# A change to a kernel

A Trainium2 kernel in raw Bass. Each change is traced through the code before it is run; then its result is given, and at the end why.

## The inputs

From the reference program:

~~~python
D_MODEL = 1024
BATCH = 1
SEQ = 1024
DEPTH = 1
HEAD_DIM = 64
ATTN_WIDTH = 3 * D_MODEL // 4
N_ATTN_HEADS = ATTN_WIDTH // HEAD_DIM
CONV_WIDTH = D_MODEL - ATTN_WIDTH
MIX_WIDTH = ATTN_WIDTH + CONV_WIDTH
IN_WIDTH = 4 * ATTN_WIDTH + 4 * CONV_WIDTH
CONV_K = 3
DILATED_PATTERNS = ((128, 1), (512, 4), (2048, 16))
BLOCK = 128
ROPE_THETA = 10000.0
NORM_EPS = 1e-6
N_MEM = 256
EPS = 1e-6
MLSTM_HEADS = 4
MLSTM_HEAD_DIM = D_MODEL // MLSTM_HEADS
MLSTM_DIM = MLSTM_HEADS * MLSTM_HEAD_DIM
MLSTM_CHUNK = 128
CONV_WIDTH_2 = 4
SGU_GROUPS = 8
SGU_GROUP_DIM = D_MODEL // SGU_GROUPS
SGU_DIM = SGU_GROUPS * SGU_GROUP_DIM
SGU_CHUNK = 128
N_BRANCH = 2
IN_WIDTHS = (2 * MLSTM_DIM, MLSTM_DIM, MLSTM_DIM, MLSTM_HEADS, MLSTM_HEADS, SGU_DIM, SGU_DIM, N_BRANCH * D_MODEL)
IN_DIM = sum(IN_WIDTHS)
SPLIT_POINTS = tuple(int(s) for s in np.cumsum(IN_WIDTHS)[:-1])
XATTN_HEADS = 4
XATTN_HEAD_DIM = D_MODEL // XATTN_HEADS
XATTN_DIM = XATTN_HEADS * XATTN_HEAD_DIM
def setup_inputs(seed=0):
    out = dict(first_inputs(seed))
    for name, value in second_inputs(seed + 1).items():
        if name != "x":
            out[name + "_2"] = value
    return out
def setup_inputs(seed=0):
    import zlib
    import numpy as np
    out = dict(_drawn_inputs(seed))
    spreads = {}
    factors = {'norm_post_g': 4.059,
     'norm_mix_g_2': 3.753,
     'b_gate_2': 8.0,
     'conv_b_2': 49.031,
     'mh_norm_g_2': 6.629,
     'sgu_norm_g_2': 8.0,
     'b_s_2': 5.117,
     'norm_x_g_2': 8.0,
     'norm_mem_g_2': 8.0,
     'norm_moe_g_2': 3.042,
     'b_rg_2': 34.19,
     'b_re_2': 19.67,
     'norm_f_g_2': 7.917}
    for name, (base, spread) in spreads.items():
        noise = np.random.default_rng([zlib.crc32(name.encode()), seed]).standard_normal(out[name].shape)
        drawn = base * np.exp(spread * noise) if base else spread * noise
        out[name] = __import__('jax').numpy.asarray(drawn.astype(out[name].dtype))
    for name, factor in factors.items():
        out[name] = (out[name] * factor).astype(out[name].dtype)
    return out
~~~

## The kernel

This version passes the check below. Parts that the changes do not touch are left out, as marked.

~~~python
import math
from contextlib import ExitStack
import numpy as np
import concourse.bass as bass
from concourse import mybir
F32 = mybir.dt.float32
F32R = mybir.dt.float32r
I32 = mybir.dt.int32
U32 = mybir.dt.uint32
ALU = mybir.AluOpType
ACT = mybir.ActivationFunctionType
AX = mybir.AxisListType.X
P = 128
D = 1024
S = 1024
KC = D // P
NT = S // P
BANK = 512
EPS = 1e-6
NEG = -1e30
HD = 64
AW = 768
NH = AW // HD
# ... lines 24 to 26 left out
NMEM = 256
NE, NG, EPG, FF = 32, 4, 8, 512
NEXTRA = 2 * S // P
NBLK = NE + NEXTRA
NOWHERE = 8 * S
# ... lines 32 to 38 stand in the diff
    CONST_AT[_n] = _at
    _at += _w
CONST_W = _at
def shape_constants():
    c = {n: np.zeros((P, w), np.float32) for n, w in CONST_COLS.items()}
# ... lines 44 to 49 left out
    c["tokid"][:] = p[:, None] + P * np.arange(NT)[None, :]
    c["blk"][:] = P * np.arange(NBLK)[None, :]
    for h in range(MH):
        c["sel"][h, h * P:(h + 1) * P] = 1
# ... lines 54 to 61 stand in the diff
    return np.ascontiguousarray(np.concatenate([c[n] for n in CONST_COLS], axis=1).astype(np.float32))
class Tally:
    def __init__(self, nc, ctx, name):
        self.sem, self.n = ctx.enter_context(nc.semaphore(name)), 0
    def inc(self, ins, by=1):
# ... lines 67 to 69 left out
class Core:
    def __init__(self, nc, io, ctx):
        self.nc, self.io, self.ctx, self.in_use = nc, io, ctx, []
        self.small = ctx.enter_context(nc.sbuf_tensor("const_small", [P, CONST_AT["cos"]], F32))
        self.const_in, self.const_rest = (ctx.enter_context(nc.semaphore(n)) for n in ("const_in", "const_rest"))
# ... lines 75 to 77 left out
    def sem(self, name):
        self.in_use.append(self.nc.alloc_semaphore(name=name))
        return self.in_use[-1]
    def retire_semaphores(self, keep=()):
# ... lines 82 to 85 left out
    def const(self, name):
        return self.small[:, CONST_AT[name]:CONST_AT[name] + CONST_COLS[name]]
    def const_dram(self, name):
        return self.io["consts"][:, CONST_AT[name]:CONST_AT[name] + CONST_COLS[name]]
# ... lines 90 to 95 left out
class Split:
    def __init__(self, nc, stack, name, shape, side=None):
        self.hi = stack.enter_context(nc.sbuf_tensor(f"{name}_hi", shape, F32R, side=side))
        self.lo = stack.enter_context(nc.sbuf_tensor(f"{name}_lo", shape, F32R, side=side))
HEADS_OF_CHUNK = {"vo": 2, "g": 4}
class Weights:
    def __init__(self, c, stack, tag, sources, groups, R=12, pre=KC, first=None, side=None):
        nc, tag = c.nc, f"{tag}_w"
        self.c, self.tag, self.sources, self.groups, self.R, self.pre = c, tag, sources, groups, R, pre
# ... lines 105 to 111 left out
        self.done, self.freed = c.sem(f"{tag}_done"), c.sem(f"{tag}_freed")
        self.sems = self.raw_in + [self.hi_done, self.lo_done, self.chunk_used, self.done, self.freed]
# ... lines 114 to 117 left out
        self.first = {i: min((g for g, x in enumerate(groups) if x[0] == i), default=0) for i in range(len(sources))}
# ... lines 119 to 145 left out
    def load(self, sp, q0=0, q1=None):
        for q in range(q0, 2 * len(self.sources) if q1 is None else q1):
            pieces, w = self.sources[q // 2]
            if q >= 2:
                sp.wait_ge(self.lo_done, 4 * (q - 1))
            at, k0 = 0, KC // 2 * (q % 2)
            for src in pieces:
                wide = src.shape[-1]
                sp.dma_start(self.half(q, w)[:, :, at:at + wide], src[:, k0:k0 + KC // 2, :]
                             ).then_inc(self.raw_in[q % 2], 16)
                at += wide
    def round_hi(self, engine, emit, n):
# ... lines 158 to 160 left out
        if n >= self.R:
            i, k = divmod(n - self.R, KC)
            if n - self.R in self.by_heads:
                engine.wait_ge(self.done, self.by_heads[n - self.R] + 1)
# ... lines 165 to 186 left out
    def before(self, act, g):
        if g >= len(self.groups):
            return
        copy = lambda out, in_: self.c.nc.scalar.activation(out, in_, ACT.Copy)
        if g == 0:
            for n in range(self.pre, KC):
                self.round_hi(act, copy, n)
        for n in self.beside(g):
            self.round_hi(act, copy, n)
    def beside(self, g):
        i, kind = self.groups[g][0:2]
# ... lines 198 to 211 left out
def by_rows(w, a, b):
    return w.rearrange("(p k) n -> p k n", k=KC)[:, :, a:b]
# ... lines 214 to 231 left out
        i, kind, a, w, t = weights.groups[g]
# ... lines 233 to 241 left out
def matmul_groups(pe, weights, hT, ps, n_banks, span=None, begun=0):
# ... lines 243 to 245 left out
    for g in span or range(len(weights.groups)):
        i, kind, a, w, t = weights.groups[g]
# ... lines 248 to 268 left out
        ins.then_inc(weights.done, 1)
        yield g
def first_weights(c, stack):
    w = c.io["w_in"]
    qk_cols, v_at, g_at, c_at = 2 * AW, 2 * AW, 3 * AW, 4 * AW
    sources, groups, at = [], [], {}
    at["memory"] = []
    for kind, n in (("k", 0), ("k", 1), ("v", 0), ("v", 1), ("vo", 0), ("vo", 1), ("g", 0), ("g", 1)):
        i, g0, per = len(sources), len(groups), BANK // P
        if kind in "kv":
# ... lines 279 to 287 left out
        at["memory"].append((kind, n, range(g0, len(groups))))
# ... lines 289 to 296 stand in the diff
        sources.append(([by_rows(w, v_at + a, v_at + a + wd)], wd))
    at["conv"] = len(groups)
    for j in range(CW // P):
        for half in range(2):
# ... lines 301 to 306 left out
        for sub in range(wd // P):
# ... lines 308 to 311 left out
    weights = Weights(c, stack, "p1", sources, groups, R=11, pre=0)
    weights.at = at
    return weights
class HeadBuffers:
    def __init__(self, c, stack):
# ... lines 317 to 319 left out
        first = stack.enter_context(nc.sbuf_tensor("att_qk_first", [P, 2, S], F32))
        self.logc = stack.enter_context(nc.sbuf_tensor("logc", [P, S], F32))[:, :]
        self.scales = stack.enter_context(nc.sbuf_tensor("att_scales", [P, 2, BANK], F32))
        self.v_rows = stack.enter_context(nc.sbuf_tensor("att_v", [P, 2, 2 * BANK], F32))
        self.v = self.v_rows[:, :, :].rearrange("p b (t d) -> p b t d", t=NT)
        self.qk = [first, None]
        self.logc_in = c.sem("logc_in")
        self.qk_in, self.v_in = [c.sem(f"att_qk_in{b}") for b in range(2)], [c.sem(f"att_v_in{b}") for b in range(2)]
    def extend(self, c, stack):
        self.qk[1] = stack.enter_context(c.nc.sbuf_tensor("att_qk", [P, 2, S], F32))
    def load_qk(self, engine, hp, q_dram, k_dram):
        b = hp % 2
        engine.dma_start(self.qk[b][:, 0, :], q_dram[hp]).then_inc(self.qk_in[b], 16)
        engine.dma_start(self.qk[b][:, 1, :], k_dram[hp]).then_inc(self.qk_in[b], 16)
# ... lines 334 to 336 left out
def memory_products(pe, weights, kT, vT, ps, n_banks, span):
    for g in span:
        i, kind, a, w, t = weights.groups[g]
# ... lines 340 to 361 left out
        ins.then_inc(weights.done, 1)
        yield g
def project_first(c, weights, hT, q_dram, k_dram, v_dram, mixT, heads, vo_dram, g_dram):
    nc, io = c.nc, c.io
    groups, at = weights.groups, weights.at
    n_0 = at["q"]
# ... lines 368 to 370 left out
    n_qk, n_v, n_c = at["v"], at["conv"], at["gate"]
    n_src = groups[n_0][0]
    mem_t = io["mem_2"].rearrange("(t p) d -> t p d", p=P)
    vT, kT, mnT = (Halves(hT.hi[:, :, a:a + NMEM], hT.lo[:, :, a:a + NMEM]) for a in range(NMEM, S, NMEM))
    TM, PAIRS = NMEM // P, 4
    v_rows = v_dram.rearrange("(t p) d -> t p d", p=P)
    x_t = io["x"].rearrange("(t p) d -> t p d", p=P)
    NB, SLOTS = 4, 4
    n_xs, n_x, n_sq, n_gain = mixT[:, 0:2, :], mixT[:, 2:2 + SLOTS, :], mixT[:, 6, :], mixT[:, 7, :]
    m_x = n_x[:, SLOTS - TM:SLOTS, :]
    with ExitStack() as s:
# ... lines 382 to 384 left out
        g_in, x_in = c.sem("n1_g_in"), [c.sem(f"n1_x_in{b}") for b in range(SLOTS)]
        rms_ready, scaled, turned = c.sem("n1_rms"), c.sem("n1_scaled"), c.sem("n1_turned")
        rounded, rest, eps_ready = c.sem("n1_rounded"), c.sem("n1_rest"), c.sem("n1_eps")
        m_ss = s.enter_context(nc.sbuf_tensor("nm_ss", [P, 3, TM], F32))
        m_rms, m_scaled, m_turned, m_rounded, m_rest, halves_hi = (c.sem(f"nm_{n}") for n in (
# ... lines 390 to 415 stand in the diff
            return cz[:, u // 2 % PAIRS, u % 2 * BANK:(u % 2 + 1) * BANK]
        def stored(u):
            return m_out[u % PAIRS], 16 * (u // PAIRS + 1)
        def evict(engine, copy, g):
            u = place[g] // 2
            engine.wait_ge(done, g + 1)
# ... lines 422 to 425 left out
        with nc.Block() as block:
            @block.sync
# ... lines 428 to 435 stand in the diff
                sp.dma_start(n_gain, io["norm_pre_g"].partition_broadcast(P)).then_inc(g_in, 16)
                weights.load(sp, 2, 4)
                sp.dma_start(c.small[:, P:], io["consts"][:, P:CONST_AT["cos"]]).then_inc(c.const_rest, 16)
# ... lines 439 to 452 stand in the diff
                sp.wait_ge(conv_done, CW // P)
                heads.load_qk(sp, 0, q_dram, k_dram)
                sp.dma_start(heads.logc, c.const_dram("logc")).then_inc(heads.logc_in, 16)
                heads.load_v(sp, 0, v_dram)
# ... lines 457 to 463 stand in the diff
                                       io["conv_w"][:, j * P:(j + 1) * P].rearrange("j (c o) -> c j o", o=1)
                                       ).then_inc(tables_in, 16)
                for u in range(len(made) // 2):
                    kind, n, g = made[2 * u]
                    a, t = groups[g][2], groups[g][4]
                    if kind == "vo":
                        dst = vo_dram[n, :, 2 * a:2 * a + 2, :]
                    else:
                        k = BANK // P * n + t
                        dst = g_dram[a, :, k:k + 2, :]
                    pool.wait_ge(freed, g + 2)
                    pool.dma_start(dst, cz[:, u % PAIRS, :].rearrange("p (k n) -> p k n", k=2)).then_inc(stored(u)[0], 16)
                pool.wait_ge(weights.lo_done, KC * (n_src + 1))
# ... lines 477 to 490 stand in the diff
                        pe.wait_ge(rest, t)
                    for k in range(KC):
                        ins = pe.transpose(pn[:, k * P:(k + 1) * P], n_xs[:, t % 2, k::KC], c.const("ident"))
                    ins.then_inc(turned, 1)
                pe.wait_ge(c.const_in, 16)
                for t in range(TM):
                    pe.wait_ge(m_scaled, t + 1)
                    for k in range(KC):
                        ins = pe.transpose(m_pt[t][:, k * P:(k + 1) * P], n_xs[:, t, k::KC], c.const("ident"))
                    ins.then_inc(m_turned, 1)
# ... lines 501 to 521 stand in the diff
                    dve.wait_ge(rms_ready, t + 1)
                    c.vstep(dve, nc.vector.reciprocal(ss[:, 2, t:t + 1], ss[:, 1, t:t + 1]))
                    if t == 0:
                        dve.wait_ge(g_in, 16)
                    if t >= 2:
                        dve.wait_ge(turned, t - 1)
                    nc.vector.scalar_tensor_tensor(n_xs[:, t % 2, :], n_x[:, t % SLOTS, :], ss[:, 2, t:t + 1], n_gain,
                                                   ALU.mult, ALU.mult).then_inc(scaled, 1)
                def take_low_rows(t):
                    sl = slice(t * P, (t + 1) * P)
# ... lines 532 to 556 stand in the diff
                    nc.vector.tensor_tensor(mnT.lo[:, :, sl], m_pt[t].rearrange("p (k n) -> p k n", k=KC),
                                            mnT.hi[:, :, sl].bitcast(F32), ALU.subtract).then_inc(m_rest, 1)
                nc.vector.memset(eps[:, :], EPS).then_inc(eps_ready, 1)
                dve.wait_ge(m_gain_in, 16)
                for t in range(TM):
                    dve.wait_ge(m_in[t], 16)
                    dve.wait_ge(m_rms, t + 1)
                    c.vstep(dve, nc.vector.reciprocal(m_ss[:, 2, t:t + 1], m_ss[:, 1, t:t + 1]))
                    nc.vector.scalar_tensor_tensor(n_xs[:, t, :], m_x[:, t, :], m_ss[:, 2, t:t + 1], m_gain,
                                                   ALU.mult, ALU.mult).then_inc(m_scaled, 1)
                memory_low(0)
                memory_low(1)
# ... lines 569 to 580 stand in the diff
                        dve.wait_ge(halves_hi, list(halves_at).index(g) + 1)
                        dve.wait_ge(freed, g)
                        nc.vector.tensor_tensor(half.lo[:, j, :], ps[:, g % NB, 0:NMEM], half.hi[:, j, :].bitcast(F32),
# ... lines 584 to 600 stand in the diff
                    c.vstep(dve, nc.vector.tensor_tensor(cu[:, 2:S + 2], cz[:, 2, :], cz[:, 0, :], ALU.mult))
                    c.vstep(dve, nc.vector.tensor_scalar(cz[:, 0, :], cu[:, 0:S], cw[:, 0, j:j + 1], None, ALU.mult))
                    for tap in (1, 2):
                        c.vstep(dve, nc.vector.scalar_tensor_tensor(cz[:, 0, :], cu[:, tap:tap + S],
                                                                    cw[:, tap, j:j + 1], cz[:, 0, :],
                                                                    ALU.mult, ALU.add))
                    c.vstep(dve, nc.vector.tensor_tensor(cz[:, 0, :], cz[:, 0, :], cz[:, 1, :], ALU.mult))
                    nc.vector.tensor_tensor(mixT[:, AW // P + j, :], cz[:, 0, :], cz[:, 3, :],
# ... lines 609 to 628 stand in the diff
                                                      accum_out=ss[:, 0, t:t + 1]))
                    nc.scalar.activation(ss[:, 1, t:t + 1], ss[:, 0, t:t + 1], ACT.Sqrt, scale=1.0 / D,
                                         bias=eps[:, :]).then_inc(rms_ready, 1)
                def take_high_rows(t):
                    act.wait_ge(turned, t + 1)
# ... lines 634 to 640 stand in the diff
                    act.wait_ge(m_in[t], 16)
                    c.astep(act, nc.scalar.activation(m_junk, m_x[:, t, :], ACT.Square, accum_out=m_ss[:, 0, t:t + 1]))
                    nc.scalar.activation(m_ss[:, 1, t:t + 1], m_ss[:, 0, t:t + 1], ACT.Sqrt, scale=1.0 / D,
                                         bias=eps[:, :]).then_inc(m_rms, 1)
                for t in range(TM):
                    act.wait_ge(m_turned, t + 1)
                    nc.scalar.activation(mnT.hi[:, :, t * P:(t + 1) * P], m_pt[t].rearrange("p (k n) -> p k n", k=KC),
# ... lines 648 to 657 stand in the diff
                        act.wait_ge(done, g + 1)
# ... lines 659 to 683 stand in the diff
                        if m >= 2:
                            act.wait_ge(v_out[m % 2], 16 * (m // 2))
                        nc.scalar.activation(v_sb[:, m % 2, 0:wd], ps[:, g % NB, 0:wd], ACT.Copy).then_inc(freed, 1)
                    elif g >= n_c:
                        chunk, half = at[g]
# ... lines 689 to 702 left out
def attention(c, heads, q_dram, k_dram, v_dram, mixT, next_weights):
    nc, io = c.nc, c.io
    HALF, PAIRS = NT // 2, NH // 2
# ... lines 706 to 710 left out
        hp, half, j = block_at(n)
        return max(0, j - HALF * half) * P
    def rows_before(n):
        hp, half, j = block_at(n)
# ... lines 715 to 732 left out
    with ExitStack() as s:
        heads.extend(c, s)
        logc, qk, vs, scales = heads.logc, heads.qk, heads.v, heads.scales
# ... lines 736 to 761 left out
        with nc.Block() as block:
# ... lines 763 to 788 left out
            def _(pe):
# ... lines 790 to 801 left out
                def turn(n, k):
                    hp, half, j = block_at(n)
                    if j == 0 and k == 0:
                        pe.wait_ge(expd, 2 * rows_before(n))
                    if n >= 1:
                        pe.wait_ge(kept[k], n)
                    for a in range(max(j, HALF * half), HALF * half + HALF):
                        r, at = a % HALF, (a * (a + 1) // 2 + j) * P
                        ins = pe.transpose(ps_t[:, k, r * P:(r + 1) * P], sc[:, k, at:at + P], c.const("ident"))
                    ins.then_inc(turned, 1)
# ... lines 812 to 849 left out
            def _(dve):
# ... lines 851 to 863 left out
                def keep(n):
                    at = first_column(n)
                    dve.wait_ge(turned, 2 * n + 1)
                    if n >= RING:
                        dve.wait_ge(summed, n - RING + 1)
                    nc.vector.tensor_copy(pT[:, n % RING, 0, at:], ps_t[:, 0, at:]).then_inc(kept[0], 1)
# ... lines 870 to 902 left out
                def keep(n):
                    at = first_column(n)
                    act.wait_ge(turned, 2 * n + 2)
                    if n >= RING:
                        act.wait_ge(summed, n - RING + 1)
                    nc.scalar.activation(pT[:, n % RING, 1, at:], ps_t[:, 1, at:], ACT.Copy).then_inc(kept[1], 1)
# ... lines 909 to 928 left out
    sources = [([by_chunks(w, n * BANK, (n + 1) * BANK)], BANK) for n in range(2)]
    return Weights(c, stack, tag, sources, [], R=2 * KC, pre=2 * KC, side="right")
# ... lines 931 to 935 left out
        self.ps = ps
        self.done, self.rounded, self.rest = c.sem(f"{tag}_done"), c.sem(f"{tag}_rounded"), c.sem(f"{tag}_rest")
# ... lines 938 to 949 left out
def project_out(c, tag, weights, plain, cols, src, dst, gain, hT_lo=None, post_gain=None, next_weights=None,
                ahead=None, begun=None):
# ... lines 952 to 969 left out
        pt = s.enter_context(nc.psum_tensor(f"{tag}_pt", [P, D], F32))
# ... lines 971 to 981 left out
        def tile(buffer, t):
            return buffer[:, :, t * P:(t + 1) * P]
# ... lines 984 to 990 left out
                def store(t):
                    sp.wait_ge(y_ready, t + 1)
                    sp.dma_start(dst_t[t], x[:, t % 2, :]).then_inc(y_out[t % 2], 16)
# ... lines 994 to 1023 left out
                def turn(t):
                    pe.wait_ge(scaled, t + 1)
                    if t >= 1:
                        pe.wait_ge(taken, t)
                    for k in range(KC):
                        ins = pe.transpose(pt[:, k * P:(k + 1) * P], xs[:, k::KC], c.const("ident"))
                    ins.then_inc(turned, 1)
# ... lines 1031 to 1124 left out
    sources = [([by_rows(w, at + n * BANK, at + (n + 1) * BANK)], BANK) for n in range(D // BANK)]
    groups = [(panel0 + n, "rows", 0, BANK, t) for n in range(D // BANK) for t in range(NT)]
# ... lines 1127 to 1129 left out
    sources, groups = [], []
    for at in (SV_AT, U_AT, GB_AT):
        a, b = row_panels(w, at, len(sources))
        sources, groups = sources + a, groups + b
    for n in range(D // BANK):
        for at in (O_AT, GA_AT):
# ... lines 1136 to 1142 left out
        for sub in range(BANK // P):
# ... lines 1144 to 1149 left out
    nc, io = c.nc, c.io
    groups = weights.groups
    span, halves, chunks = weights.part(*SGU_PANELS)
    per = len(span) // 3
    NB = 4
# ... lines 1155 to 1166 left out
        done, freed = weights.done, weights.freed
# ... lines 1168 to 1264 left out
    nc, io = c.nc, c.io
    groups = weights.groups
    span, halves, chunks = weights.part(*GATE_PANELS)
    NB = 4
# ... lines 1269 to 1274 left out
        done, freed = weights.done, weights.freed
# ... lines 1276 to 1335 left out
        self.qk = stack.enter_context(c.nc.sbuf_tensor("ml_qk_first", [P, 2 * KC, P], F32, side="right"))
# ... lines 1337 to 1355 left out
    def keep(self, engine):
        for n in range(2):
            engine.dma_start(self.dram[:, n, :, :].rearrange("t h n -> h t n"),
                             self.rows(n).rearrange("h (t n) -> h t n", t=NT)).then_inc(self.kept, 16)
    def load(self, engine, t):
        engine.dma_start(self.wide[:, t % 2, :], self.dram[t].rearrange("k h n -> (k h n)").partition_broadcast(P)
                         ).then_inc(self.landed[t % 2], 16)
# ... lines 1363 to 1367 left out
    nc, io = c.nc, c.io
    w = io["w_in_2"]
    groups = weights.groups
    span, halves, chunks_ = weights.part(*QKV_PANELS)
    NB, NSUB, TAPS = 4, 2 * D // P, 4
# ... lines 1373 to 1377 left out
        rows = s.enter_context(nc.sbuf_tensor("ml_rows", [MH, 4, S], F32))
# ... lines 1379 to 1384 left out
        cb = s.enter_context(nc.sbuf_tensor("qk_bias", [P, NSUB], F32))
# ... lines 1386 to 1393 left out
        done, freed, if_done = weights.done, weights.freed, c.sem("if_done")
        pads, conv_ready, silu_done = c.sem("qk_pads"), c.sem("qk_conv_ready"), c.sem("qk_silu_done")
        qk_out, v_out = [c.sem(f"qk2_out{b}") for b in range(2)], [c.sem(f"v2_out{b}") for b in range(2)]
# ... lines 1397 to 1578 left out
    nc, io = c.nc, c.io
# ... lines 1580 to 1585 left out
        second = s.enter_context(nc.sbuf_tensor("ml_qk", [P, 2 * KC, P], F32))
# ... lines 1587 to 1606 left out
        n_done, c_done, m_turned = c.sem("ml_n_done"), c.sem("ml_c_done"), c.sem("ml_m_turned")
# ... lines 1608 to 1845 left out
                def scale_rows(t):
                    act.wait_ge(rstd_ready, t + 1)
                    for h in range(MH):
                        rows = hh[:, t % 2, h * MD:(h + 1) * MD]
                        ins = nc.scalar.activation(rows, rows, ACT.Copy, scale=ss[:, 2, h:h + 1])
                    ins.then_inc(rows_scaled, 1)
# ... lines 1852 to 1886 left out
    sources = [([g_dram[pair]], BANK) for pair in range(2)]
    groups = [(pair, "rows", 0, BANK, t) for pair in range(2) for t in range(NT)]
# ... lines 1889 to 1892 left out
        self.weights = Weights(c, stack, "o3", [([w[n]], BANK) for n in range(2)], [], R=2 * KC, pre=KC + 3, first=KC + 3,
                               side="right")
        self.m_hi = stack.enter_context(nc.sbuf_tensor("o3_m_hi", [P, 2, KC, P], F32R, side="right"))
        self.ps = stack.enter_context(nc.psum_tensor("o3_ps_first", [P, 2, BANK], F32, side="right"))
# ... lines 1897 to 1904 left out
    nc, groups, out_w = c.nc, weights.groups, begun.weights
    N, NB, MP, R = len(groups), 4, BANK // P, MD ** -0.5
    with ExitStack() as s:
        first = s.enter_context(nc.sbuf_tensor("xa_first", [P, MP, S], F32))
        pr = s.enter_context(nc.sbuf_tensor("xa_p", [P, 2, BANK], F32))
        mx = s.enter_context(nc.sbuf_tensor("xa_max", [P, 4, N, 2], F32))
        pt = s.enter_context(nc.psum_tensor("xa_pt", [P, 2, BANK], F32))
        maxed, normed, turned, kept, moved = (c.sem(f"xa_{n}") for n in ("maxed", "normed", "turned", "kept", "moved"))
        done, freed = weights.done, weights.freed
        def tile(buffer, t):
            return buffer[:, :, t * P:(t + 1) * P]
# ... lines 1916 to 1935 left out
                def turn(i):
                    pe.wait_ge(normed, i + 1)
                    if i >= 2:
                        pe.wait_ge(kept, i - 1)
                    for b in range(MP):
                        ins = pe.transpose(pt[:, i % 2, b * P:(b + 1) * P], pr[:, i % 2, b * P:(b + 1) * P],
                                           c.const("ident"))
                    ins.then_inc(turned, 1)
# ... lines 1944 to 1973 left out
                def keep(i):
                    act.wait_ge(turned, i + 1)
                    panel, t = divmod(i, NT)
                    out = tile(pT, t)[:, MP:KC, :] if panel else tile(first, t)
                    nc.scalar.activation(out, pt[:, i % 2, :].rearrange("p (b n) -> p b n", b=MP), ACT.Copy
                                         ).then_inc(kept, 1)
# ... lines 1980 to 2001 left out
    io = c.io
# ... lines 2003 to 2009 left out
        def sb(name, shape, dt=F32R):
# ... lines 2011 to 2016 left out
        self.at = 0
# ... lines 2018 to 2048 left out
    weights, m_hi, rounded = begun.weights, begun.m_hi, begun.rounded
# ... lines 2050 to 2057 left out
        ps = begun.ps, s.enter_context(nc.psum_tensor("o3_ps_second", [P, 2, BANK], F32))
        pt = s.enter_context(nc.psum_tensor("o3_pt", [P, D], F32))
        slots_ps = s.enter_context(nc.psum_tensor("rt_pt", [P, BANK], F32))
    pn, pk = (ps[0][:, n, 0:NE * NT].rearrange("p (e t) -> p e t", t=NT) for n in range(2))
    g_in, w_in, x_in = c.sem("o3_g_in"), c.sem("rt_w_in"), [c.sem(f"o3_x_in{b}") for b in range(2)]
# ... lines 2063 to 2070 left out
    def tile(buffer, t):
        return buffer[:, :, t * P:(t + 1) * P]
# ... lines 2073 to 2075 left out
        def store(t):
            sp.wait_ge(y_ready, t + 1)
            sp.dma_start(dst_t[t], x[:, t % 2, :]).then_inc(y_out[t % 2], 16)
# ... lines 2079 to 2105 left out
        expert_weights.load(sp, 1, down=False)
        sp.wait_ge(first_rows, 16)
        expert_weights.load(sp, 0, up=False)
        expert_weights.load(sp, 1, up=False)
# ... lines 2110 to 2119 left out
        nc.gpsimd.tensor_copy(earlier, c.const("before")).then_inc(filled, 1)
# ... lines 2121 to 2139 left out
        def turn(t):
            pe.wait_ge(y_ready, t + 1)
            if t >= 1:
                pe.wait_ge(columns, t)
            for k in range(KC):
                ins = pe.transpose(pt[:, k * P:(k + 1) * P], x[:, t % 2, k::KC], c.const("ident"))
                if t == NT - 1 and k == KC // 2 - 1:
                    ins.then_inc(turned_half, 1)
            ins.then_inc(turned, 1)
# ... lines 2149 to 2405 left out
    def load(self, sp, b, up_lo=None, down_lo=None, up=True, down=True):
        if b < NE:
            at = slice(b, b + 1)
        else:
            at = bass.ds(sp.value_load(self.extra_expert[0:1, b - NE:b - NE + 1], min_val=0, max_val=NE - 1), 1)
        j = b % 2
        if up:
            if b >= 2:
                sp.wait_ge(up_lo, 4 * (b - 2) + 2)
            sp.dma_start(self.w1s[j][:, :], self.w1[at].rearrange("e p n -> (e p) n")).then_inc(self.w1_in[j], 16)
            if b >= 2:
                sp.wait_ge(up_lo, 4 * (b - 2) + 4)
            sp.dma_start(self.w3s[j][:, :], self.w3[at].rearrange("e p n -> (e p) n")).then_inc(self.w3_in[j], 16)
        if down:
            if b >= 2:
                sp.wait_ge(down_lo, 2 * (b - 2) + 2)
            sp.dma_start(self.w2s[j][:, :], self.w2[at].rearrange("e p n -> (e p) n")).then_inc(self.w2_in[j], 16)
def experts(c, weights, xn, y_rows, slot_token, slot_row, n_rest, xg, x3, tail, gates, out, routing):
    nc = c.nc
    KF, HALF, RING, NB = FF // P, KC // 2 * FF, 4, NE + 1
# ... lines 2426 to 2443 left out
        for half in range(2):
# ... lines 2445 to 2453 left out
        def sb(name, shape, dt=F32):
# ... lines 2455 to 2499 left out
                def load(i):
                    e = sp.value_load(weights.extra_expert[0:1, bass.ds(i + 1, 1)], min_val=0, max_val=NE - 1)
                    sp.wait_ge(r_free, i + 1)
                    for m, w in (("w1", weights.w1), ("w3", weights.w3), ("w2", weights.w2)):
                        sp.dma_start(raws[m][0][:, :], w[bass.ds(e, 1)].rearrange("e p n -> (e p) n")).then_inc(r_w_in, 16)
# ... lines 2505 to 2665 left out
                def store(b, n):
                    act.wait_ge(used, n + 1)
                    if b >= 2:
                        act.wait_ge(y_out[b % 2], 16 * (b // 2))
                    nc.scalar.activation(y[:, b % 2, :], p_y[:, :], ACT.Copy).then_inc(y_ready, 1)
# ... lines 2671 to 2751 left out
    nc, io = c.nc, c.io
# ... lines 2753 to 2834 left out
def build(nc, io):
    def scratch(name, rows):
        return nc.dram_tensor(name, (rows, D), F32, kind="Internal").ap()
# ... lines 2838 to 2847 left out
    with ExitStack() as ctx:
        c = Core(nc, io, ctx)
        def table(name, shape, dt=I32):
            return ctx.enter_context(nc.sbuf_tensor(name, shape, dt))
# ... lines 2852 to 2854 left out
        with ExitStack() as late:
            with ExitStack() as front:
                front.enter_context(nc.sbuf_tensor("right_rest", [P, ALIGN - 8], F32, side="right"))
# ... lines 2858 to 2861 left out
                cols = front.enter_context(nc.sbuf_tensor("split_cols", [P, KC, S], F32R, side="right"))
                with ExitStack() as left:
                    with ExitStack() as s:
                        with ExitStack() as s_heads:
                            heads = HeadBuffers(c, s_heads)
                            with ExitStack() as s1:
                                weights = first_weights(c, s1)
                                hT = Split(nc, s1, "hT", [P, KC, S])
# ... lines 2870 to 2873 left out
                        hT_lo = left.enter_context(nc.sbuf_tensor("h2T_lo", [P, KC, S], F32R))
# ... lines 2875 to 2881 left out
                    hT = Halves(cols, hT_lo)
# ... lines 2883 to 2892 left out
                with ExitStack() as left:
                    with rows, ExitStack() as s:
# ... lines 2895 to 2898 left out
                        memory = memory_weights(c, left, score_w)
                        hT_lo = left.enter_context(nc.sbuf_tensor("h3T_lo", [P, KC, S], F32R))
# ... lines 2901 to 2904 left out
                    c.retire_semaphores(memory.sems)
# ... lines 2906 to 2924 left out
def kernel(**inputs):
# ... lines 2926 to 2928 left out
    arrays = {}
    for name in INS:
# ... lines 2931 to 2936 stand in the diff
    for name, w in (("w_xo_panels", wo), ("w_xq_T_panels", wq_T)):
        arrays[name] = np.ascontiguousarray(w.reshape(KC, P, D // BANK, BANK).transpose(2, 1, 0, 3))
    arrays["consts"] = shape_constants()
    io = {n: nc.dram_tensor(n, a.shape, mybir.dt.from_np(a.dtype), kind="ExternalInput").ap() for n, a in arrays.items()}
    io["out"] = nc.dram_tensor("out", (S, D), F32, kind="ExternalOutput").ap()
# ... lines 2942 to 2944 left out
~~~

## The check

Each version is built for the chip and then run in the instruction-level simulator with its race detector on. The run must end, and the outputs must be finite and agree with the reference within bounds. A version can fail by a data race, a semaphore race, a deadlock, NaN or inf, wrong values, a read of memory that it has not written, or a refusal by the build. The simulator fills memory that was never written with NaN and refuses most reads of bytes that still belong to an earlier tile. The race detector takes semaphore waits and drains, with what follows from them, as order. Queue order serves between TensorE's matmuls and transposes, except in the row-tile case below; on another engine it does not order a compute instruction's write after an earlier compute instruction's read, whatever the distance. It also counts as data races, when nothing orders them, two engines on one PSUM bank and 32-partition quadrant, reads included; two matmuls from different row tiles of one tiling mode into one bank and quadrant; and two Pool instructions in which different Q7 cores both read or both write the same 16 partitions, the cores being counted from each operand's start partition. A wait on an engine's compute instruction covers its earlier compute instructions. Most reads of SBUF or PSUM bytes last written under another tensor's name are refused, padding included.

## Change 1, to the kernel above

~~~diff
--- before.py
+++ after.py
@@ -32,7 +32,7 @@
 ALIGN = 32
 LINE = 128
 CONST_COLS = dict(ident=P, ones=P, causal=P, before=P, iota=P, tokid=NT, blk=NBLK, sel=MH * P, iota32=NT * NE,
-                  cos=NT * 32, sin=NT * 32, logc=S)
+                  cos=S, sin=S, logc=S)
 CONST_AT = {}
 _at = 0
 for _n, _w in CONST_COLS.items():
@@ -54,8 +54,8 @@
     c["iota32"][:] = np.tile(np.arange(NE), NT)[None, :]
     inv = np.float32(10000.0) ** (-np.arange(32, dtype=np.float32) * np.float32(2.0) / np.float32(64))
     ang = np.arange(S, dtype=np.float32)[:, None] * inv[None, :].astype(np.float32)
-    c["cos"][:] = np.cos(ang).reshape(NT, P, 32).transpose(1, 0, 2).reshape(P, -1)
-    c["sin"][:] = np.sin(ang).reshape(NT, P, 32).transpose(1, 0, 2).reshape(P, -1)
+    c["cos"][:] = np.tile(np.cos(ang).T, (P // 32, 1))
+    c["sin"][:] = np.tile(np.sin(ang).T, (P // 32, 1))
     d = p[:, None] + (S - P) - np.arange(S)[None, :]
     n = sum(((d >= 0) & (d <= w) & (d % r == 0)).astype(np.float32) for w, r in ((128, 1), (512, 4), (2048, 16)))
     c["logc"][:] = np.where(n > 0, np.log(np.maximum(n, 1)) / np.float32(SCALE), NEG)
@@ -289,8 +289,8 @@
         sources.append(([panel], BANK))
     at["q"] = len(groups)
     for i in range(qk_cols // BANK):
-        groups += [(len(sources), "rows", 0, BANK, t) for t in range(NT)]
-        sources.append(([by_rows(w, i * BANK, (i + 1) * BANK)], BANK))
+        groups += [(len(sources), "cols", sub * P, BANK, half) for half in range(2) for sub in range(BANK // P)]
+        sources.append(([c.io["w_qk_panels"][i]], BANK))
     at["v"] = len(groups)
     for a, wd in ((0, BANK), (BANK, AW - BANK)):
         groups += [(len(sources), "rows", 0, wd, t) for t in range(NT)]
@@ -390,26 +390,23 @@
             "rms", "scaled", "turned", "rounded", "rest", "halves_hi"))
         m_in, m_gain_in = [c.sem(f"nm_in{t}") for t in range(TM)], c.sem("nm_gain_in")
         m_out = [c.sem(f"nm_out{b}") for b in range(PAIRS)]
-        cs = s.enter_context(nc.sbuf_tensor("rope_cs", [P, 2 * NT * 32], F32))
-        rot = s.enter_context(nc.sbuf_tensor("rope_rot", [P, 2, BANK], F32))
-        rb = s.enter_context(nc.sbuf_tensor("rope_b", [P, BANK], F32))
+        cs = s.enter_context(nc.sbuf_tensor("rope_cs", [P, 2, S], F32))
+        rot = s.enter_context(nc.sbuf_tensor("rope_rot", [P, 2, 2, BANK], F32))
         cw = s.enter_context(nc.sbuf_tensor("conv_taps", [P, 3, CW // P], F32))
         cz, v_sb = heads.conv_z, heads.v_rows
         cu = s.enter_context(nc.sbuf_tensor("conv_u", [P, S + 2], F32))
         ps = s.enter_context(nc.psum_tensor("p1_ps", [P, NB, BANK], F32))
         pt = s.enter_context(nc.psum_tensor("p1_pt", [P, 2, BANK], F32))
-        qk_sb = s.enter_context(nc.sbuf_tensor("p1_qk", [P, 2, BANK // P, P], F32))
         tables_in = c.sem("rope_tables_in")
         done, freed = weights.done, weights.freed
         qk_out, v_out = [c.sem(f"qk_out{b}") for b in range(2)], [c.sem(f"v_out{b}") for b in range(2)]
-        rot_ready, rot_turned, rot_kept = c.sem("rot_ready"), c.sem("rot_turned"), c.sem("rot_kept")
+        rot_ready = c.sem("rot_ready")
         conv_done = c.sem("conv_done")
-        cos = cs[:, 0:NT * 32].rearrange("p (t f) -> p t f", t=NT)
-        sin = cs[:, NT * 32:2 * NT * 32].rearrange("p (t f) -> p t f", t=NT)
-        NHB = BANK // HD
-        rows_turned = [at["v", KC // 2 * n + 2] for n in range(2)]
-        m_junk = qk_sb[:, :, :, :].rearrange("p a j n -> p (a j n)")
-        m_gain = rot[:, :, :].rearrange("p a n -> p (a n)")
+        N_PAIRS = (n_qk - n_0) // 2
+        turned_behind = {at["memory"][i][2][1]: t for t, i in enumerate((2, 3, 6, 7))}
+        measured_at, scaled_at = {6: 0, 7: 1, 10: 2, 13: 3, 18: 4, 22: 5, 26: 6, 30: 7}, {7: 0, 8: 1, 12: 2, 16: 3, 36: 4, 44: 5}
+        m_junk = n_sq
+        m_gain = rot[:, 0, :, :].rearrange("p a n -> p (a n)")
         m_pt = pn[:, :], pt[:, :, :].rearrange("p a n -> p (a n)")
         def staged(g):
             u = place[g]
@@ -428,8 +425,8 @@
             def _(sp):
                 def load_rows(t):
                     sp.dma_start(n_x[:, t % SLOTS, :], x_t[t]).then_inc(x_in[t % SLOTS], 16)
-                sp.dma_start(m_x[:, 0, :], mem_t[0]).then_inc(m_in[0], 16)
-                sp.dma_start(c.const("ident"), c.const_dram("ident")).then_inc(c.const_in, 16)
+                for t in range(TM):
+                    sp.dma_start(m_x[:, t, :], mem_t[t]).then_inc(m_in[t], 16)
                 weights.load(sp, 0, 2)
                 for t in range(SLOTS - TM):
                     load_rows(t)
@@ -439,14 +436,16 @@
                 for t in range(TM):
                     sp.wait_ge(m_scaled, t + 1)
                     load_rows(SLOTS - TM + t)
-                weights.load(sp, 4, 2 * (n_src + 1))
+                weights.load(sp, 4, 8)
                 for t in range(SLOTS, NT):
                     sp.wait_ge(scaled, t - SLOTS + 1)
                     load_rows(t)
-                weights.load(sp, 2 * (n_src + 1))
+                    if t == SLOTS + 1:
+                        weights.load(sp, 8, 10)
+                weights.load(sp, 10)
                 sp.wait_ge(c.const_rest, 16)
                 for b in range(2):
-                    sp.wait_ge(qk_out[b], 32 * (n_qk - n_0) // 2)
+                    sp.wait_ge(qk_out[b], 32 * N_PAIRS // 2)
                     sp.wait_ge(v_out[b], 16 * (n_v - n_qk) // 2)
                 for u in range(len(made) // 2 - PAIRS, len(made) // 2):
                     sp.wait_ge(*stored(u))
@@ -457,7 +456,8 @@
             @block.gpsimd
             def _(pool):
                 a = CONST_AT["cos"]
-                pool.dma_start(cs[:, :], io["consts"][:, a:a + 2 * NT * 32]).then_inc(tables_in, 16)
+                pool.wait_ge(m_scaled, TM)
+                pool.dma_start(cs[:, :, :].rearrange("p a s -> p (a s)"), io["consts"][:, a:a + 2 * S]).then_inc(tables_in, 16)
                 for j in range(CW // P):
                     with nc.allow_non_contiguous_dma(reason="a few hundred taps, once"):
                         pool.dma_start(cw[:, :, j:j + 1],
@@ -477,14 +477,6 @@
                 weights.take_los(pool, (KC * (n_src + 1), weights.n_chunks))
             @block.tensor
             def _(pe):
-                def turn(g):
-                    pe.wait_ge(rot_ready, g + 1)
-                    if g >= 2:
-                        pe.wait_ge(rot_kept, g - 1)
-                    for j in range(BANK // P):
-                        ins = pe.transpose(pt[:, g % 2, j * P:(j + 1) * P], rot[:, g % 2, j * P:(j + 1) * P],
-                                           c.const("ident"))
-                    ins.then_inc(rot_turned, 1)
                 def turn_rows(t):
                     pe.wait_ge(scaled, t + 1)
                     if t >= 1:
@@ -501,21 +493,19 @@
                 pe.wait_ge(m_rest, TM)
                 for kind, n, span in at["memory"]:
                     if kind in "kv":
-                        for g in matmul_groups(pe, weights, mnT, ps, NB, span):
-                            if kind == "v" and g == span[1]:
-                                turn_rows(n)
+                        made_here = matmul_groups(pe, weights, mnT, ps, NB, span)
                     else:
-                        for g in memory_products(pe, weights, kT, vT, ps, NB, span):
-                            pass
-                pe.wait_ge(rest, 1)
-                for at_group in matmul_groups(pe, weights, hT, ps, NB, range(n_0, len(groups))):
-                    g = at_group - n_0
-                    if 1 <= g <= n_qk - n_0:
-                        turn(g - 1)
-                    if g + 2 < NT:
-                        turn_rows(g + 2)
-                    if g + 1 < NT:
-                        pe.wait_ge(rest, g + 2)
+                        made_here = memory_products(pe, weights, kT, vT, ps, NB, span)
+                    for g in made_here:
+                        if g in turned_behind:
+                            turn_rows(turned_behind[g])
+                turn_rows(NT // 2)
+                pe.wait_ge(rest, NT // 2)
+                for g in matmul_groups(pe, weights, hT, ps, NB, range(n_0, len(groups))):
+                    if g - n_0 < NT // 2 - 1:
+                        turn_rows(NT // 2 + 1 + g - n_0)
+                    if g - n_0 == NT // 2 - 1:
+                        pe.wait_ge(rest, NT)
             @block.vector
             def _(dve):
                 def scale_rows(t):
@@ -532,25 +522,22 @@
                     dve.wait_ge(rounded, t + 1)
                     nc.vector.tensor_tensor(hT.lo[:, :, sl], pn[:, :].rearrange("p (k n) -> p k n", k=KC),
                                             hT.hi[:, :, sl].bitcast(F32), ALU.subtract).then_inc(rest, 1)
-                def rotate(g):
-                    t = g % NT
-                    z = ps[:, g % NB, :].rearrange("p (h a f) -> p h a f", h=NHB, a=2)
-                    r = rot[:, g % 2, :].rearrange("p (h a f) -> p h a f", h=NHB, a=2)
-                    b = rb[:, :].rearrange("p (h a f) -> p h a f", h=NHB, a=2)
-                    cb = cos[:, t, :].unsqueeze(1).to_broadcast([P, NHB, 32])
-                    sb = sin[:, t, :].unsqueeze(1).to_broadcast([P, NHB, 32])
-                    dve.wait_ge(done, n_0 + g + 1)
-                    if g >= 2:
-                        dve.wait_ge(rot_turned, g - 1)
-                    nc.vector.tensor_tensor(r[:, :, 0, :], z[:, :, 0, :], cb, ALU.mult)
-                    nc.vector.tensor_tensor(r[:, :, 1, :], z[:, :, 1, :], cb, ALU.mult)
-                    nc.vector.tensor_tensor(b[:, :, 0, :], z[:, :, 1, :], sb, ALU.mult)
-                    nc.vector.tensor_tensor(b[:, :, 1, :], z[:, :, 0, :], sb, ALU.mult).then_inc(freed, 1)
-                    dve.wait_ge(freed, n_0 + g + 1)
-                    nc.vector.tensor_tensor(r[:, :, 0, :], r[:, :, 0, :], b[:, :, 0, :], ALU.subtract)
-                    ins = nc.vector.tensor_tensor(r[:, :, 1, :], r[:, :, 1, :], b[:, :, 1, :], ALU.add)
-                    ins.then_inc(rot_ready, 1)
-                    dve.wait_ge(rot_ready, g + 1)
+                def rotate(w):
+                    half, g = w // 2 % 2, n_0 + 2 * w
+                    (first, second), (r, q) = (ps[:, (g + a) % NB, :] for a in range(2)), (rot[:, w % 2, a, :] for a in range(2))
+                    cos, sin = (cs[:, a, half * BANK:(half + 1) * BANK] for a in range(2))
+                    u, v = cu[:, 0:BANK], cu[:, BANK:2 * BANK]
+                    dve.wait_ge(done, g + 2)
+                    if w >= 2:
+                        dve.wait_ge(qk_out[w % 2], 32 * (w // 2))
+                    nc.vector.tensor_tensor(r, first, cos, ALU.mult)
+                    nc.vector.tensor_tensor(q, second, cos, ALU.mult)
+                    nc.vector.tensor_tensor(u, second, sin, ALU.mult)
+                    nc.vector.tensor_tensor(v, first, sin, ALU.mult).then_inc(freed, 2)
+                    dve.wait_ge(freed, g + 2)
+                    nc.vector.tensor_tensor(r, r, u, ALU.subtract)
+                    nc.vector.tensor_tensor(q, q, v, ALU.add).then_inc(rot_ready, 1)
+                    dve.wait_ge(rot_ready, w + 1)
                 def memory_low(t):
                     dve.wait_ge(m_rounded, t + 1)
                     sl = slice(t * P, (t + 1) * P)
@@ -569,12 +556,12 @@
                 for n in range(KC):
                     weights.take_lo(dve, nc.vector.tensor_tensor, n)
                 for g in range(n_0):
+                    if g in scaled_at:
+                        dve.wait_ge(m_turned, TM)
+                        scale_rows(scaled_at[g])
                     weights.take_los_beside(dve, g)
-                    if g in (7, 8):
-                        dve.wait_ge(m_turned, g - 6)
-                        scale_rows(g - 7)
-                    if g in rows_turned:
-                        take_low_rows(rows_turned.index(g))
+                    if g - 1 in turned_behind:
+                        take_low_rows(turned_behind[g - 1])
                     if g in halves_at:
                         kind, j = halves_at[g]
                         half = kT if kind == "k" else vT
@@ -584,17 +571,15 @@
                                                 ALU.subtract).then_inc(freed, 1)
                     elif g % 2:
                         evict(dve, nc.vector.tensor_copy, g)
-                for t in range(2, NT):
-                    scale_rows(t)
-                    if t >= 3:
-                        take_low_rows(t - 1)
-                    if t == 2:
+                for t in range(NT // 2, NT):
+                    if t == NT - 2:
                         dve.wait_ge(tables_in, 16 * (1 + CW // P))
-                    if t >= 2:
-                        rotate(t - 2)
-                take_low_rows(NT - 1)
-                for g in range(NT - 2, n_qk - n_0):
-                    rotate(g)
+                        rotate(0)
+                    take_low_rows(t)
+                    if t + 2 < NT:
+                        scale_rows(t + 2)
+                for w in range(1, N_PAIRS):
+                    rotate(w)
                 for j in range(CW // P):
                     dve.wait_ge(freed, n_v + 8 * (j + 1))
                     c.vstep(dve, nc.vector.memset(cu[:, 0:2], 0.0))
@@ -609,20 +594,15 @@
                                             ALU.mult).then_inc(conv_done, 1)
             @block.scalar
             def _(act):
-                def keep(g):
-                    i, t = g // NT, g % NT
-                    act.wait_ge(rot_turned, g + 1)
-                    if g >= 2:
-                        act.wait_ge(qk_out[g % 2], 32 * (g // 2))
-                    nc.scalar.activation(qk_sb[:, g % 2, :, :], pt[:, g % 2, :].rearrange("p (j n) -> p j n", j=4),
-                                         ACT.Copy).then_inc(rot_kept, 1)
-                    act.wait_ge(rot_kept, g + 1)
+                def store(w):
+                    four, half = 2 * (w // 4) + w % 2, w // 2 % 2
+                    dst = q_dram if four < NH // 4 else k_dram
+                    heads_of = dst.rearrange("c (h a f) s -> a (c h) f s", h=2, a=2)
+                    h0 = 4 * (four % (NH // 4))
+                    act.wait_ge(rot_ready, w + 1)
                     for a in range(2):
-                        chunk = 4 * i + 2 * a
-                        dst = q_dram if chunk < AW // P else k_dram
-                        act.dma_start(dst[chunk % (AW // P):chunk % (AW // P) + 2, :, t * P:(t + 1) * P
-                                          ].rearrange("j p n -> p j n"),
-                                      qk_sb[:, g % 2, 2 * a:2 * a + 2, :]).then_inc(qk_out[g % 2], 16)
+                        act.dma_start(heads_of[a, h0:h0 + 4, :, half * BANK:(half + 1) * BANK], rot[:, w % 2, a, :]
+                                      ).then_inc(qk_out[w % 2], 16)
                 def measure_rows(t):
                     act.wait_ge(x_in[t % SLOTS], 16 * (t // SLOTS + 1))
                     c.astep(act, nc.scalar.activation(n_sq, n_x[:, t % SLOTS, :], ACT.Square,
@@ -634,7 +614,7 @@
                     nc.scalar.activation(hT.hi[:, :, t * P:(t + 1) * P], pn[:, :].rearrange("p (k n) -> p k n", k=KC),
                                          ACT.Copy).then_inc(rounded, 1)
                 act.dma_start(m_gain, io["norm_mem_g_2"].partition_broadcast(P)).then_inc(m_gain_in, 16)
-                act.dma_start(m_x[:, 1, :], mem_t[1]).then_inc(m_in[1], 16)
+                act.dma_start(c.const("ident"), c.const_dram("ident")).then_inc(c.const_in, 16)
                 act.wait_ge(eps_ready, 1)
                 c.astep(act, nc.scalar.activation(ss[:, 1, 0:1], eps[:, :], ACT.Sqrt))
                 for t in range(TM):
@@ -648,10 +628,10 @@
                                          ACT.Copy).then_inc(m_rounded, 1)
                 for g in range(n_0):
                     weights.before(act, g)
-                    if g in (6, 7):
-                        measure_rows(g - 6)
-                    if g in rows_turned:
-                        take_high_rows(rows_turned.index(g))
+                    if g in measured_at:
+                        measure_rows(measured_at[g])
+                    if g - 1 in turned_behind:
+                        take_high_rows(turned_behind[g - 1])
                     if g in halves_at:
                         kind, j = halves_at[g]
                         half = kT if kind == "k" else vT
@@ -659,25 +639,20 @@
                         nc.scalar.activation(half.hi[:, j, :], ps[:, g % NB, 0:NMEM], ACT.Copy).then_inc(halves_hi, 1)
                     elif g % 2 == 0:
                         evict(act, lambda out, in_: nc.scalar.activation(out, in_, ACT.Copy), g)
-                for t in range(2, NT):
-                    measure_rows(t)
-                    if t >= 3:
-                        take_high_rows(t - 1)
-                    if t == 4:
+                for t in range(NT // 2, NT):
+                    take_high_rows(t)
+                    if t == NT // 2:
                         weights.before(act, n_0)
-                    if t >= 3:
-                        keep(t - 3)
-                take_high_rows(NT - 1)
-                for g in range(NT - 3, n_qk - n_0):
-                    weights.before(act, n_0 + g + 1)
-                    keep(g)
+                for g in range(1, n_qk - n_0):
+                    weights.before(act, n_0 + g)
+                    if g % 2:
+                        store(g // 2)
                 for u in range(len(made) // 2 - PAIRS, len(made) // 2):
                     act.wait_ge(*stored(u))
                 act.wait_ge(freed, n_qk)
                 for g in range(n_qk, len(groups)):
                     i, kind, a, wd, t = groups[g]
-                    if g > n_qk:
-                        weights.before(act, g)
+                    weights.before(act, g)
                     act.wait_ge(done, g + 1)
                     if g < n_v:
                         a, m = (0 if g - n_qk < NT else BANK), g - n_qk
@@ -2931,6 +2906,9 @@
         a = np.asarray(inputs[name])
         arrays[name] = np.ascontiguousarray(a if name in WHOLE else a[0])
     arrays["w_s_T"] = np.ascontiguousarray(np.asarray(inputs["w_s_2"])[0].transpose(0, 2, 1))
+    qk = np.arange(2 * AW).reshape(2 * NH // 4, 4, 2, HD // 2).transpose(0, 2, 1, 3).reshape(-1)
+    w_qk = np.asarray(inputs["w_in"])[:, qk]
+    arrays["w_qk_panels"] = np.ascontiguousarray(w_qk.reshape(P, KC, 2 * AW // BANK, BANK).transpose(2, 0, 1, 3))
     wq, wkv, wo = (np.asarray(inputs[n])[0] for n in ("w_xq_2", "w_xkv_2", "w_xo_2"))
     wq_T = wq.reshape(P, KC, D).transpose(2, 1, 0).reshape(D, D)
     arrays["w_xkv_panels"] = np.ascontiguousarray(wkv.reshape(P, KC, 2 * D // BANK, BANK).transpose(2, 0, 1, 3))
~~~

### Trace

1. Hunks in order.
 - Constants: `cos`, `sin` become [P, S], tiled from [32, S].
 - `first_weights`: the q/k groups become "cols" over `w_qk_panels`.
 - Buffers: `rope_cs` [P,2,S], `rope_rot` [P,2,2,BANK]; `rope_b`, `p1_qk`, `rot_turned`, `rot_kept` go; `m_junk` becomes `n_sq`, `m_gain` becomes `rot[:, 0]`.
 - Sync: both memory rows load here, and weight loads interleave with x rows.
 - Pool: waits for `m_scaled`, then loads `cs`.
 - Tensor: `turn` goes; row transposes move behind groups named in `turned_behind`.
 - Vector: `rotate(w)` takes two banks, scratch in `cu`; scaling moves to `scaled_at`.
 - Scalar: `keep` becomes `store`; `measured_at`; identity load.
 - Host: permuted `w_qk_panels`.

2. Tables and permutation. Row p of `cos` holds frequency p % 32. `reshape(6, 4, 2, 32).transpose(0, 2, 1, 3)` gives, per four heads, 128 first-half columns (head, f), then 128 second-half ones. A 512-column panel holds two fours. The host layout [3, P, KC, 512] puts row p*KC+k at (p, k), as `by_rows` does. Panel order and table agree.

3. Group order. Each source emits half 0 with sub 0..3, then half 1. Pair w=0 is four 0 half 0, w=1 is four 1 half 0, w=2 is four 0 half 1. `half = w // 2 % 2` and `four = 2 * (w // 4) + w % 2` match. The last, w=11, gives four 5, half 1; `four < 3` is q, otherwise k, with h0 = 4*(5 % 3) = 8. The view `"c (h a f) s -> a (c h) f s"` merges c and h at one stride (64 rows of S). Values: r = first·cos − second·sin, q = second·cos + first·sin, as before.

4. Is the store's operand pair legal? The destination is [4, 32, 512], the source [128, 512]: 65,536 elements each, in the same order. The SBUF side keeps partitions in dim 0. Whether the builder insists on equal ranks is not printed; this stays a risk.

5. `rotate` hazards. Each vector instruction has at most one PSUM input (`first` or `second`), so the limit of one PSUM tensor input per VectorE instruction, which the Trainium skill states, holds. The four products end in `.then_inc(freed, 2)`, then `dve.wait_ge(freed, g + 2)` covers r, q, u, v before the in-place ops. `dve.wait_ge(rot_ready, w + 1)` closes the reuse of u and v, and conv's later memset of `cu`.

6. Does an increment of 2 break a count? At w=0, `freed` goes n_0 to n_0+2; group n_0+4 needs about n_0+1 under four banks, so the jump satisfies it. At w=11 it reaches n_qk, which Scalar awaits before v. The Trainium skill speaks of compute increments of 1; no printed line shows a refusal of 2.

7. `rot` slots. w=2 waits `qk_out[0]` at 32, both DMAs of `store(0)`; w=11 waits `qk_out[1]` at 160, five stores. The tail waits 32*12//2 = 192 = six stores of 32. Intermediate counts are never awaited. `rot[:, 0]` holds `m_gain` first: its reads end in `m_scaled`, PE waits for those before transposing, and `rotate(0)` waits `done` n_0+2. Ordered.

8. Memory groups: k and v spans have four groups each, by `per`, so v0 starts at 8 and v1 at 12. The vo and g spans are partly left out; the store indices suggest eight each, giving n_0=48 and `turned_behind` {9:0, 13:1, 33:2, 41:3}.

9. Row pipeline by hand. Scalar measures row 0 at 6; Vector scales it at 7 after `m_turned` = 2; PE turns it behind 9; Scalar and Vector take it at 10, making `rest` 1. Row 1: scaled at 8, turned behind 13 after `rest` 1, taken at 14. Row 2: scaled at 12 needs `turned` 1, met. Row 3: at 16 needs 2, met. Row 4: at 36 needs `turned` 3, given behind 33. Row 5: at 44 needs 4, behind 41.

10. After memory, PE turns row 4 (`rest` 4, `scaled` 5). Rows 5, 6, 7 go behind the first three q groups, before the wait `rest >= 8` that precedes half 1. Vector: t=4 takes low 4, scales 6; t=5 takes low 5, scales 7; t=6 runs `rotate(0)`, which needs only groups n_0 and n_0+1; then lows 6 and 7. Row 7's turn needs `rest` 7, which does not need group n_0+3. No cycle.

11. Can Sync's order lock up? Rows 4 and 5 wait `scaled` 1 and 2 (Vector 7, 8). q=8, 9 need `lo_done` 28 and 32. Row 6 waits `scaled` 3 (Vector 12), row 7 `scaled` 4 (Vector 16). Only then comes q=10, source 5. Its first chunk, 40, would replace chunk 29 of v1; with eight chunks beside each source's groups it is first due at group 16, and Vector's scaling at 16 precedes `take_los_beside`. `beside` is left out, but the printed ring leaves no cycle in view. `measured_at` 26 and 30 ask for rows 6 and 7, already released.

12. Scalar's loop. `before(n_0)`, then n_0+1..n_0+23, then n_qk onward: each once. `store(g // 2)` at odd g needs only groups up to n_0+g, while `rotate(w)` needs `store(w-2)`; the slack is two pairs.

13. Aliases. `m_junk` is `mixT[:, 6]`, apart from `m_x` in 4..5; `c.astep` orders it before row measuring. Conv overwrites it after Vector has awaited `rms_ready` 8. The identity load still raises `const_in`, awaited by PE. `pn` is retaken only after `m_rest`, then after each `rest`.

14. Space: `cs` +6144, `rot` +4096, `rope_b` −2048, `p1_qk` −4096, net +4096 bytes per partition. The total cannot be formed from the printed lines.

15. Forecast. No race, cycle or wrong index follows from the printed lines. The riskiest new access is `rotate` overwriting `rot` under earlier stores, closed by `dve.wait_ge(qk_out[w % 2], 32 * (w // 2))`. The remaining doubts are build refusals: space, the store's shapes and the increment of 2. A pass is forecast.

Verdict before the run: it passes the check (chance of passing: 77 in 100).

### Result

The version passed the check. It also gave the right result on a Trainium2 chip.

## Why change 1 passed

A near version deadlocked:

~~~text
DeadlockException: Deadlock detected!
simulate(): machine quiescent with 8 timeline(s) still parked — deadlock:
  Core 0: DVE waits for ACT, ACT waits for SP, SP waits for DVE.
  The program has branches, so an instruction said to be still to come may never run.
  Core 0: DVE is stuck at I-3113 (TensorTensor, kernel.py:173): p1_w_hi_done (Sem112) is 24 and must be >= 25. ACT I-3600 (Activation, kernel.py:190) would add 1, but comes 1 instruction after I-3599, where ACT is stuck; 111 more instructions would add to it.
[cut]
~~~

From that version to this one:

~~~diff
--- before.py
+++ after.py
@@ -437,10 +437,10 @@
                     sp.wait_ge(m_scaled, t + 1)
                     load_rows(SLOTS - TM + t)
-                weights.load(sp, 4, 6)
+                weights.load(sp, 4, 8)
                 for t in range(SLOTS, NT):
                     sp.wait_ge(scaled, t - SLOTS + 1)
                     load_rows(t)
                     if t == SLOTS + 1:
-                        weights.load(sp, 6, 10)
+                        weights.load(sp, 8, 10)
                 weights.load(sp, 10)
                 sp.wait_ge(c.const_rest, 16)
@@ -557,8 +557,8 @@
                     weights.take_lo(dve, nc.vector.tensor_tensor, n)
                 for g in range(n_0):
-                    weights.take_los_beside(dve, g)
                     if g in scaled_at:
                         dve.wait_ge(m_turned, TM)
                         scale_rows(scaled_at[g])
+                    weights.take_los_beside(dve, g)
                     if g - 1 in turned_behind:
                         take_low_rows(turned_behind[g - 1])
~~~

The version holds because Sync, Scalar and Vector form a chain that never closes. Sync holds x rows 4 to 7 behind `sp.wait_ge(scaled, t - SLOTS + 1)`. Weight loads queued after those rows wait as well, and Vector reaches `scale_rows` only after the low halves it takes earlier.

The near version closed the chain. Its `weights.load(sp, 4, 6)` left halves 6 and 7, source 3, behind row 5, which waits for `scaled` 2. Vector ran `take_los_beside(dve, g)` before `scale_rows`. The message stops `p1_w_hi_done` at 24, three sources of eight chunks, where 25 is needed: source 3's first chunk. Scalar would raise it but waits for Sync, and Sync waits for Vector. Sync's own line is cut; likely it is row 5's wait, with Vector at group 8, just short of `scale_rows(1)`.

Here `weights.load(sp, 4, 8)` issues halves 6 and 7 before any `scaled` wait. `scale_rows(scaled_at[g])` also precedes `take_los_beside`. The latter likely matters again at group 16: row 7 needs `scaled` 4 before `weights.load(sp, 10)` brings source 5. Either edit alone: not run. The deciding rule, that a queue stops at an unmet wait, comes from the message.

The trace in hindsight. Step 11 decided it: it walked Sync's queue, matched each `scaled` wait to the Vector group that meets it, and found that scaling at group 16 comes before `take_los_beside`. It skipped halves 6 and 7, where the near version stopped, so `weights.load(sp, 4, 8)` goes unexamined, and step 15 named the `rot` reuse as riskiest instead. Steps 8 and 11 rest on left-out lines (spans and `beside`), step 6 on the unseen freed wait, step 13 on the body of `astep`. The pass settles the doubts over space, the store's shapes and the increment of 2, and the chip run gave the right result.

To carry over. When a change interleaves weight loads with row loads on one DMA-issuing queue, check for each load that the engine meeting the waits ahead of it can get there without that load's own data.
